# Hybrid gated-MLP and state-space block with Winograd matrix products

A Trainium2 kernel in Tile, and a series of changes to it. Each change is traced through the code, then its result is given.

The kernel projects a normalised 1024 × 1024 input through `w_in`, mostly one pair of 128-column blocks at a time. Each pair is seven Winograd products, and every fp32 operand is split into a high and a low F32R half, so one product is three groups of four matmuls into a PSUM bank. `pair` gathers the bank results into the SBUF tiles `c1` and `c2` with the Scalar and Vector engines and hands them to the callbacks `done1` and `done2`. Each product ends in `run_tasks`, which advances `slot` and runs the side work queued by `later`; the state-space steps, two further projections and the output projection follow. Tracked dependencies, the slots of each tag and the instructions pinned in program order decide what waits for what.

## The inputs

The reference program's inputs, by name, type and shape:

~~~text
x: float32 [1, 1024, 1024]
c: float32 [1, 1024]
ada_w: float32 [1, 1024, 3072]
ada_b: float32 [1, 3072]
norm_w: float32 [1, 1024]
w_in: float32 [1, 1024, 11296]
gm_ln_w: float32 [1, 1024]
gm_ln_b: float32 [1, 1024]
gm_ws: float32 [1, 8, 128, 128]
gm_bs: float32 [1, 8, 128]
conv_w: float32 [1, 4, 4096]
conv_b: float32 [1, 4096]
dt_bias: float32 [1, 32]
a_log: float32 [1, 32]
d_skip: float32 [1, 32]
ssm_norm_w: float32 [1, 2048]
w_proj_a: float32 [1, 1024, 1024]
w_proj_b: float32 [1, 2048, 1024]
w_out: float32 [1, 1024, 1024]
final_norm_w: float32 [1024]
~~~

## The kernel

This version passes the check below. Parts that the changes do not touch are left out, as marked.

~~~python
from contextlib import ExitStack
import concourse.bass as bass
import concourse.tile as tile
from concourse import mybir
from concourse._compat import with_exitstack
from concourse.masks import make_identity
F32 = mybir.dt.float32
F32R = mybir.dt.float32r
I32 = mybir.dt.int32
AF = mybir.ActivationFunctionType
ALU = mybir.AluOpType
PSUM = bass.MemoryType.PSUM
DRAM = bass.MemoryType.DRAM
P = 128
D = 1024
S = 1024
KT = D // P
NCH = S // P
NG = 8
HPG = 4
NH = 32
HD = 64
EPS = 1e-6
COL_U, COL_V, COL_ZG = 0, 1024, 2048
COL_Z = 3072
COL_XBC = 5120
COL_DT = 9216
COL_GA, COL_GB = 9248, 10272
# ... lines 29 to 35 left out
):
    nc = tc.nc
    V, A, G, PE = nc.vector, nc.scalar, nc.gpsimd, nc.tensor
# ... lines 39 to 42 left out
    dram = ctx.enter_context(tc.tile_pool(name="dram", bufs=1, space=DRAM))
    def dt_(shape, name):
        return dram.tile(shape, F32, name=name, tag=name)
# ... lines 46 to 54 left out
    wb_d = [dram.tile([P, 5, 2, 512], F32, name=f"wb_d{k}", tag=f"wb_d{k}") for k in range(KT)]
    s_d = [dt_([P, 4, 6, 256], f"s_d{g}") for g in range(NG)]
    const = ctx.enter_context(tc.tile_pool(name="const", bufs=1))
    def cst(shape, name, dt=F32):
        return const.tile(shape, dt, name=name, tag=name)
    pin = tc.keep_in_program_order
    def mm(acc, l, r, first=True, last=True):
        pin(PE.matmul(acc, l, r, start=first, stop=last))
    def tp(dst, src, idn):
        pin(PE.transpose(dst, src, idn))
    def f32(t):
        return t.bitcast(F32)
    def load(dst, src):
        pin(nc.sync.dma_start(dst, src))
    def store(dst, src):
        nc.scalar.dma_start(dst, src)
# ... lines 71 to 97 left out
    cd = cst([P, NCH * NH], "cd")
    ssq = cst([P, NG * NCH], "ssq")
    conv_wt = cwt.rearrange("p (k i) -> p k i", k=4)
    conv_bt = par2[:, 0:32]
    snw = par2[:, 32:48]
    lnw = par2[:, 48:56]
    lnb = par2[:, 56:64]
    hpool = tc.tile_pool(name="hpool", bufs=1, reuse_waits="tile")
    hp = hpool.__enter__()
    BN = ("b11", "t2", "t3", "t1", "t4", "b21", "b22")
    bop = {}
    for nm in BN:
        bop[nm] = [[hp.tile([P, 512], F32R, name=f"{nm}{v}{k}", tag=f"{nm}{v}{k}") for k in range(4)] for v in "hl"]
    KS = (0, 4, 1, 5, 2, 6, 3, 7)
    W0 = 288
    NB0 = 3
    ps0 = tc.tile_pool(name="ps0", bufs=1, space=PSUM)
    psum0 = ps0.__enter__()
    def ax(name, tag="pm"):
        return psum0.tile([P, 512], F32, name=name, tag=tag, bufs=1)
    hfs = {}
    def last_split(nm):
        hi, lo, t = bop[nm][0][3], bop[nm][1][3], hfs[{"t1": (3, 0), "t2": (7, 1), "t3": (3, 1), "t4": (7, 0)}[nm]]
        pin(A.copy(hi, t))
        pin(V.tensor_sub(lo, t, f32(hi)))
    w4pool = tc.tile_pool(name="w4pool", bufs=1, side="right", reuse_waits="tile")
    w4p = w4pool.__enter__()
    w4 = [w4p, 6]
    def wide(name, dt=F32):
        return w4[0].tile([P, S], dt, name=name, tag="w4", bufs=w4[1])
    with tc.tile_pool(name="p0", bufs=1, reuse_waits="tile") as p0:
        pxs = {(0, 0): ax("px0_0", "px")}
        pp = ax("pp")
        accw = [psum0.tile([P, 1024], F32, name=f"acc{i}", tag=f"acc{i}") for i in range(NB0)]
        accs = [[t[:, 0:512], t[:, 512:1024]] for t in accw]
        xt = [p0.tile([P, D], F32, name=f"x{t}", tag=f"x{t}") for t in range(NCH)]
        aw, wk = {}, {}
        pms, mds, hhs = {}, {}, {}
        def aw_tile(n):
            return p0.tile([P, KT, 2, P], F32, name=f"aw{n}", tag="aw", bufs=2)
        hf2 = {}
        def hf_tile(k, h):
            if k not in hf2:
                hf2[k] = wide(f"hf{k}")
            return hf2[k][:, h * 512 : (h + 1) * 512]
        aw[0] = aw_tile(0)
        hfs[0, 0] = hf_tile(0, 0)
        pk = p0.tile([P, P], F32, name="pk", tag="pk")
        V.memset(pk, 0.0)
        scz = p0.tile([P, KT, 32], F32, name="scz", tag="scz")
        V.memset(scz, 0.0)
        pkb = p0.tile([P, 2, P], F32, name="pkb", tag="pkb")
# ... lines 150 to 161 left out
        def load_w0(n):
            k = KS[n]
            raw = p0.tile([P, W0], F32, name=f"w0r{n}", tag="w0r", bufs=2)
            hi = p0.tile([P, W0], F32R, name=f"w0h{n}", tag="w0h", bufs=2)
            lo = p0.tile([P, W0], F32R, name=f"w0l{n}", tag="w0l", bufs=2)
            load(raw, w_in[k * P : (k + 1) * P, COL_DT : COL_DT + W0])
            wk[n] = (raw, hi, lo)
        def split_w0(n):
            raw, hi, lo = wk[n]
            pin(A.copy(hi, raw))
            pin(V.tensor_sub(lo, raw, f32(hi)))
        def load_x(ts):
            for t in ts:
                load(xt[t], x[t * P : (t + 1) * P, :])
# ... lines 176 to 186 left out
        def warm(n):
            for _ in range(n):
                mm(accs[2][1][:, 0:P], ident, ones)
# ... lines 190 to 197 left out
        def matvec(n):
# ... lines 199 to 203 left out
            row = p0.tile([P, 256], F32, name=f"row{n}", tag="row", bufs=2)
            pin(V.tensor_copy(row, pm[:, 0:256]) if n == 0 else A.copy(row, pm[:, 0:256]))
            mds[n] = row
        def modulation(n):
# ... lines 208 to 210 left out
            md = p0.tile([P, 2], F32, name=f"md{n}", tag="md", bufs=3)
# ... lines 212 to 215 left out
        def transposes(n, h):
            k = KS[n]
            px = pxs[n, h] if n + h == 0 else ax(f"px{n}_{h}", "px")
            for i in range(4):
                tp(px[:, i * P : (i + 1) * P], xt[4 * h + i][:, k * P : (k + 1) * P], ident)
            pxs[n, h] = px
# ... lines 222 to 240 left out
        def t_split(nm, k, t):
            hi, lo = bop[nm][0][k], bop[nm][1][k]
            A.copy(hi, t)
            V.tensor_sub(lo, t, f32(hi))
        def t_first(k):
            b11, b12 = hfs[k, 0], hfs[k, 1]
            V.tensor_sub(b11, b12, b11)
            t_split("t1", k, b11)
        def t_second(k):
            b11, b12, b22 = hfs[k, 0], hfs[k, 1], hfs[k + 4, 1]
            V.tensor_sub(b12, b22, b12)
            V.tensor_sub(b22, b22, b11)
        def t_third(k):
            b21, b22 = hfs[k + 4, 0], hfs[k + 4, 1]
            V.tensor_sub(b21, b21, b22)
            t_split("t2", k, b22)
        def t_parts(k):
            t_split("t3", k, hfs[k, 1])
            t_split("t4", k, hfs[k + 4, 0])
# ... lines 260 to 278 left out
        def halves(n):
            return (0, 1) if KS[n] < 4 else (1, 0)
        sq0 = p0.tile([P, NCH], F32, name="sq0", tag="sq0")
        rs = p0.tile([P, NCH], F32, name="rs", tag="rs")
        junk = p0.tile([P, D], F32, name="junk", tag="junk")
        def square(t):
            pin(A.activation(junk, xt[t], AF.Square, accum_out=sq0[:, t : t + 1]))
        def factors(b):
            bs = slice(4 * b, 4 * b + 4)
            pin(V.tensor_scalar(sq0[:, bs], sq0[:, bs], 1.0 / D, EPS, op0=ALU.mult, op1=ALU.add))
            pin(G.tensor_tensor(rs[:, bs], sq0[:, bs], nhalf[:, bs], op=ALU.pow))
        def normed(t, half, eng):
            part = xt[t][:, half * 512 : (half + 1) * 512]
            if eng is A:
                pin(A.mul(part, part, rs[:, t : t + 1]))
            else:
                pin(V.tensor_scalar_mul(part, part, rs[:, t : t + 1]))
# ... lines 296 to 364 left out
    wpool = tc.tile_pool(name="wpool", bufs=1, reuse_waits="tile")
    wp = wpool.__enter__()
    wspool = tc.tile_pool(name="wspool", bufs=1, reuse_waits="tile")
    wsp = wspool.__enter__()
    gmpool = tc.tile_pool(name="gmpool", bufs=1, side="right", reuse_waits="tile")
    gm = gmpool.__enter__()
    gxpool = tc.tile_pool(name="gxpool", bufs=1, side="right", reuse_waits="tile")
    gx = gxpool.__enter__()
    def first_gate(i):
        sg = wide(f"sg{i}")
        for h in range(2):
            pin(A.activation(sg[:, h * 512 : (h + 1) * 512], accs[i][h], AF.Tanh, scale=0.5))
        store(th_d[(i - 1) * P : i * P, :], sg)
    def first_dt():
        dtt = wide("dtt")[0:NH, :]
        for h in range(2):
            pin(V.tensor_copy(dtt[:, h * 512 : (h + 1) * 512], accs[0][h][0:NH, :]))
        store(dt_d, dtt)
    def bank(name):
        return psum.tile([P, 512], F32, name=name, tag="bk", bufs=8)
    tasks = []
    slot = [0]
    def later(delay, f, *a):
        tasks.append((slot[0] + delay, f, a))
    def run_tasks():
        slot[0] += 1
        due = [t for t in tasks if t[0] <= slot[0]]
        for t in due:
            tasks.remove(t)
            t[1](*t[2])
    def wt(name, tag, bufs, dt=F32R):
        return (wsp if tag == "ws" else wp).tile([P, 512], dt, name=name, tag=tag, bufs=bufs)
    def split(name, t, keep):
        hi, lo = wt(f"{name}h", "wh", 8), wt(f"{name}l", "wl", 8)
        keep(A.copy(hi, t))
        keep(V.tensor_sub(lo, t, f32(hi)))
        return hi, lo
    def pair_weights(name, c1, c2, pinned=False):
        a = {}
        for nm, col, k0 in (("11", c1, 0), ("21", c2, 0), ("22", c2, 4), ("12", c1, 4)):
            a[nm] = t = wt(f"a{nm}{name}", "ws", 8, F32)
            load(t.rearrange("p (k c) -> p k c", k=4),
                 w_in[k0 * P : (k0 + 4) * P, col : col + P].rearrange("(k p) c -> p k c", p=P))
        s1, s2, s4 = (wt(f"s{i}{name}", "ws", 8, F32) for i in (1, 2, 4))
        s3 = a["21"]
        parts = {"p1": a["11"], "p6": s2, "p7": s3, "p5": s1, "p4": a["22"], "p2": a["12"], "p3": s4}
        ops = {}
        def parts_of(*nms):
            for nm in nms:
                ops[nm] = split(f"{nm}{name}", parts[nm], pin if pinned else lambda i: i)
        if pinned:
            V.tensor_add(s1, s3, a["22"])
            V.tensor_sub(s2, s1, a["11"])
            parts_of("p1")
            last_split("t2")
            parts_of("p6")
            first_gate(2)
            last_split("t3")
            pin(V.tensor_sub(s3, a["11"], s3))
            parts_of("p7")
            first_gate(1)
            parts_of("p5")
            last_split("t4")
            first_dt()
            pin(V.tensor_sub(s4, a["12"], s2))
            parts_of("p4", "p2", "p3")
        else:
            G.tensor_add(s1, s3, a["22"])
            G.tensor_sub(s2, s1, a["11"])
            G.tensor_sub(s3, a["11"], s3)
            G.tensor_sub(s4, a["12"], s2)
            parts_of("p1", "p6", "p7", "p5", "p4", "p2", "p3")
        return ops
    def product(ps, l, bn, first=True):
        (lh, ll), (rh, rl) = l, bop[bn]
        for n, (lw, r) in enumerate(((lh, rh), (lh, rl), (ll, rh))):
            for k in range(4):
                pin(PE.matmul(ps, lw[:, k * P : (k + 1) * P], r[k], start=first and n + k == 0,
                              stop=n == 2 and k == 3, skip_group_check=not first))
        run_tasks()
    def pair(name, ops, done2, done1, after=None):
        keep = pin if after else lambda i: i
        after = after or (lambda n: None)
        pa, pb, pe, pc, pd = (bank(f"{n}{name}") for n in "abecd")
        product(pa, ops["p1"], "b11")
        c1 = wide(f"c1{name}")
        u2 = c1[:, 512:1024]
        with tc.high_priority():
            keep(A.copy(u2, pa))
        after(0)
        product(pb, ops["p6"], "t2")
        with tc.high_priority():
            keep(V.tensor_add(u2, u2, pb))
        after(1)
        c2 = wide(f"c2{name}")
        product(pe, ops["p7"], "t3")
        u3 = c2[:, 0:512]
        with tc.high_priority():
            keep(V.tensor_add(u3, u2, pe))
        after(2)
        product(pc, ops["p5"], "t1")
        with tc.high_priority():
            keep(V.tensor_add(c2[:, 512:1024], u3, pc))
        after(3)
        product(pd, ops["p4"], "t4")
        with tc.high_priority():
            keep(V.tensor_add(u3, u3, pd))
        after(4)
        done2(c2)
        product(pa, ops["p2"], "b21", False)
        with tc.high_priority():
            keep(A.copy(c1[:, 0:512], pa))
        product(pc, ops["p3"], "b22", False)
        with tc.high_priority():
            keep(V.tensor_add(u2, u2, pc))
        done1(c1)
    bsb = gm.tile([P, D], F32, name="bsb", tag="bsb")
    wst = gx.tile([P, NG, P], F32, name="wst", tag="wst")
    bst = gx.tile([P, NCH, NG, 6], F32, name="bst", tag="bst")
    mv = gx.tile([P, NCH, 2], F32, name="mv", tag="mv")
    vr = gx.tile([P, 3, NCH], F32, name="vr", tag="vr")
    def dt_part1():
        dtt = wide("dtt2")[0:NH, :]
        load(dtt, dt_d)
        sm1 = wide("sm1").rearrange("p (a n) -> p a n", a=4)
        sm2 = wide("sm2").rearrange("p (a n) -> p a n", a=4)
        later(2, dt_part1a, dtt, sm1, sm2)
    def dt_part1a(dtt, sm1, sm2):
        v3 = lambda t: t.rearrange("p (a b) -> p a b", a=NCH)
        bc = lambda t: t.unsqueeze(1).to_broadcast([P, NCH, NH])
        n = NCH * NH
        e, q, pl, dtr = (sm1[:, i] for i in range(4))
# ... lines 497 to 540 left out
    def dt_part3():
        act = wide("act")[0:NH, :]
        for q in range(2):
# ... lines 544 to 547 left out
            V.tensor_scalar_mul(act[:, q * 512 : (q + 1) * 512], pt[0:NH, :], -1.0)
        for g in range(NG):
            store(acs_d[g].rearrange("s h t -> h s t"),
                  act[HPG * g : HPG * (g + 1), :].rearrange("h (s t) -> h s t", s=4))
    def mix_weights():
        load(bsb, gm_bs.rearrange("g t -> (g t)").unsqueeze(0).to_broadcast([P, D]))
        wsn = wide("wsn").rearrange("p (g s) -> p g s", g=NG)
        load(wsn, gm_ws.rearrange("g t s -> t g s"))
        G.affine_select(out=wsn, in_=wsn, compare_op=ALU.is_ge, fill=0.0, base=0,
                        pattern=[[0, NG], [-1, P]], channel_multiplier=1)
        later(4, mix_weights2, wsn)
    def mix_weights2(wsn):
        for q in range(2):
            pw = bank(f"pw{q}")
            for i in range(4):
                tp(pw[:, i * P : (i + 1) * P], wsn[:, q * 4 + i, :], ident)
            V.tensor_copy(wst[:, q * 4 : q * 4 + 4, :], pw.rearrange("p (a b) -> p a b", a=4))
        later(3, mix_weights3)
    def mix_weights3():
        for q in range(2):
            pr = bank(f"prs{q}")
            mm(pr, ones, wst[:, q * 4 : q * 4 + 4, :].rearrange("p a b -> p (a b)"))
            for i in range(4):
                g = q * 4 + i
# ... lines 572 to 575 left out
    def gate_part(ks):
# ... lines 577 to 585 left out
        if ks[-1] == KT - 1:
            gb = gm.tile([P, D], F32, name="gb", tag="bsb")
# ... lines 588 to 598 left out
    def gated_weights(gb, k):
        w = wide(f"wog{k}")
        load(w, w_out[k * P : (k + 1) * P, :])
        G.tensor_mul(w, w, gb)
        store(wo_d[k], w)
    WB = {"p5": 0, "p7": 1, "p6": 2, "p3": 3, "p4": 4}
    quarters = [(k, j) for k in range(KT) for j in range(4)]
    wbr = {}
    def wb_load(i):
        k, j = quarters[i]
        wbr[i] = raw = pre.tile([P, 4, P], F32, name=f"wbr{i}", tag="wbr", bufs=2)
        for k0, t in ((k, raw[:, 0:4:3]), (k + KT, raw[:, 1:3])):
            load(t, w_proj_b[k0 * P : (k0 + 1) * P, :].rearrange("p (b j c) -> p j b c", b=2, j=4)[:, j])
    def wb_parts(i, name, at, n, t):
        hl = pre.tile([P, n, 2, P], F32R, name=f"{name}{i}", tag=name)
        A.copy(hl[:, :, 0], t)
        later(1, wb_low, i, hl, at, n, t)
    def wb_low(i, hl, at, n, t):
        k, j = quarters[i]
        V.tensor_sub(hl[:, :, 1], t, f32(hl[:, :, 0]))
        store(wb_d[k][:, at : at + n, :, j * P : (j + 1) * P], f32(hl))
    def wb_quarter(i):
        if i + 1 < len(quarters):
            wb_load(i + 1)
        wb_parts(i, "wba", 4, 1, wbr[i][:, 2:3])
        later(1, wb_sums, i)
# ... lines 625 to 633 left out
    def v_done(g):
        def done(cv):
            A.activation(cv, cv, AF.Gelu_apprx_tanh)
            vn = wide(f"vn{g}")
            later(3 if g < 6 else 2, v_natural, g, cv, vn, 0)
            later(4 if g < 6 else 3, v_natural, g, cv, vn, 1)
        return done
# ... lines 641 to 650 left out
    def v_stats():
        for ch in range(NCH):
            V.bn_aggr(mv[:, ch, :], bst[:, ch])
        V.tensor_scalar_add(vr[:, 0, :], mv[:, :, 1], EPS)
        rsqrt(vr[:, 1, :], vr[:, 0, :], vr[:, 2, :])
    vns = {}
    def mix_load(g):
        vns[g] = vn = wide(f"vm{g}")
        load(vn, v_d[g])
        for ch in range(NCH):
            cs = slice(ch * P, (ch + 1) * P)
            V.tensor_scalar(vn[:, cs], vn[:, cs], mv[:, ch, 0:1], vr[:, 1, ch : ch + 1],
                            op0=ALU.subtract, op1=ALU.mult)
    def mix(g):
# ... lines 665 to 676 left out
        vns[g] = ya
    def zg_done(g):
        def done(cz):
            th = wide(f"tz{g}")
            A.activation(th, cz, AF.Tanh, scale=0.5)
            V.scalar_tensor_tensor(cz, th, 1.0, cz, op0=ALU.add, op1=ALU.mult)
            V.scalar_tensor_tensor(vns[g], cz, 0.5, vns[g], op0=ALU.mult, op1=ALU.mult)
        return done
    def u_done(g):
        def done(cu):
            A.activation(cu, cu, AF.Gelu_apprx_tanh)
            G.tensor_mul(cu, cu, vns[g])
            store(ya_d[g], cu)
        return done
# ... lines 691 to 700 left out
    def z_done(g, j):
        def done(cz):
            A.activation(cz, cz, AF.Silu)
            store(s_d[g][:, :, 4 + j, :], cz.rearrange("p (s t) -> p s t", s=4))
        return done
    def gate_done(i):
        def done(cg):
            A.activation(cg, cg, AF.Tanh, scale=0.5)
            store(th_d[i * P : (i + 1) * P, :], cg)
        return done
    def gcol(i):
        return (COL_GA if i < 8 else COL_GB) + (i % 8) * P
# ... lines 713 to 716 left out
    for g in range(NG):
        convs.append((f"cb{g}", COL_XBC + (24 + g) * P, COL_XBC + (16 + g) * P,
                      conv_done(24 + g, g, 0), conv_done(16 + g, g, 1), None))
        convs.append((f"x{g}", COL_XBC + 2 * g * P, COL_XBC + (2 * g + 1) * P,
                      conv_done(2 * g, g, 2), conv_done(2 * g + 1, g, 3), None))
    light = []
    for g in range(NG):
        light.append((f"z{g}", COL_Z + 2 * g * P, COL_Z + (2 * g + 1) * P, z_done(g, 0), z_done(g, 1), None))
    gpairs = []
    for i in range(2, 16, 2):
        gpairs.append((f"g{i}", gcol(i), gcol(i + 1), gate_done(i), gate_done(i + 1), None))
    for g in range(NG):
        jobs.append(convs.pop(0))
        jobs.append((f"uz{g}", COL_U + g * P, COL_ZG + g * P, u_done(g), zg_done(g), g))
    light = [p for q in zip(light, gpairs[:5] + [None] * 3) for p in q if p]
    n_l = len(light)
    while convs or light:
        if convs:
            jobs.append(convs.pop(0))
        take = 2 if len(light) > len(convs) else 1
        for _ in range(take if convs or len(light) < 3 else len(light)):
            if light:
                jobs.append(light.pop(0))
    tail = gpairs[5:]
    def fac(t, g, s):
        return t.rearrange("p (c h) -> p c h", h=NH)[:, 2 * s : 2 * s + 2, HPG * g : HPG * (g + 1)]
    NSET = 5
    nstep, nst = [0], [0]
    class Group:
        def __init__(self, g):
            self.g, self.pre, self.st, self.yz, self.y = g, {}, None, {}, {}
        def fetch(self, s):
            g, nm = self.g, f"{self.g}_{s}"
            n = nstep[0] % NSET
            nstep[0] += 1
            pool, b = (p2r, 2) if n < 2 else (p2q, NSET - 2)
            dcy = pool.tile([P, HPG, 2, P], F32, name=f"dcy{nm}", tag="dcy", bufs=b)
            load(dcy.rearrange("p h i l -> p (h i l)"),
                 acs_d[g, s].rearrange("h t -> (h t)").unsqueeze(0).to_broadcast([P, HPG * 256]))
            sl = pool.tile([P, 6, 256], F32, name=f"sl{nm}", tag="sl", bufs=b)
            load(sl, s_d[g][:, s])
            if n < 2:
                ea = p2r.tile([P, 2, 256], F32, name=f"ea{nm}", tag="ea", bufs=2)
            else:
                ea = turn(ea_r, f"ea{nm}", F32).rearrange("p (j t) -> p j t", j=2)
            self.pre[s] = (sl, dcy, ea)
        def decay(self, s):
            g = self.g
            sl, dcy, ea = self.pre[s]
            for hh in range(2):
                A.activation(ea[hh * HD : (hh + 1) * HD],
                             dcy.rearrange("p (j e) i l -> p e j (i l)", e=2)[hh * HD : (hh + 1) * HD, hh], AF.Exp)
            d8 = dcy.rearrange("p h i l -> p (h i) l")
            G.affine_select(out=d8, in_=d8, compare_op=ALU.is_ge, fill=-1e30, base=0,
# ... lines 771 to 775 left out
        def prep(self, s):
# ... lines 777 to 787 left out
            for v, f in (("xd", dthq), ("xe", dde)):
                t = p2x.tile([P, 512], F32, name=f"{v}{nm}", tag=v, bufs=3)
# ... lines 790 to 794 left out
            bn = p2x.tile([P, 256], F32, name=f"bn{nm}", tag="bn", bufs=3)
            A.copy(bn, pc[:, 256:512])
            self.pre[s] = (sl, dcy, bn, xs[0], xs[1], ea)
        def front(self, s):
# ... lines 799 to 812 left out
            for i in range(2 if s < NCH // 2 - 1 else 1):
                pool, tag, b = st_r[nst[0] % 4 if nst[0] % 4 < 3 else 2]
                nst[0] += 1
                s2 = pool.tile([P, 512 if pool is hp else 256], F32, name=f"st{nm}_{i}", tag=tag, bufs=b)[:, 0:256]
# ... lines 817 to 835 left out
        def evacuate(self, s, yi, yn):
            g, nm = self.g, f"{self.g}_{s}"
            sl, ea = self.pre[s][0], self.pre[s][5]
            if s % 2 == 0:
                self.yz[s // 2] = p2r.tile([P, 2, 512], F32, name=f"yz{nm}", tag="w4", bufs=4)
# ... lines 841 to 848 left out
            G.tensor_add(y1[:, :, t0:], y1[:, :, t0:], m[:, :, t0:])
            G.tensor_mul(yz, y1, sl[:, 4:6])
        def post(self, q):
            g = self.g
            for j in range(2):
                store(yb_d[2 * g + j][:, q * 512 : (q + 1) * 512], self.yz[q][:, j])
            yz = self.yz[q]
            if g < NG - 2 or q == 0:
                later(5, self.squares, yz, [yz[:, j] for j in range(2)])
                later(17, self.post2, q, yz[:, 0])
            else:
                sq = [turn(r, f"sq{g}", F32) for r in (y1_r, ym_r)]
                later(1, self.squares, yz, sq, pin)
                later(9, self.post2, q, sq[0])
        def squares(self, yz, sq, keep=lambda i: i):
            for j in range(2):
                keep(A.activation(sq[j], yz[:, j], AF.Square))
            keep(G.tensor_add(sq[0], sq[0], sq[1]))
        def post2(self, q, sq):
            g = self.g
            pq = bank(f"pq{g}_{q}")
            for i in range(4):
                mm(pq[:, i : i + 1], sq[:, i * P : (i + 1) * P], ones[:, 0:1])
            V.tensor_scalar(ssq[:, g * NCH + q * 4 : g * NCH + q * 4 + 4], pq[:, 0:4], 1.0 / 256, EPS,
                            op0=ALU.mult, op1=ALU.add)
            if q == 1:
                c8 = slice(g * NCH, (g + 1) * NCH)
                G.tensor_tensor(ssq[:, c8], ssq[:, c8], nhalf, op=ALU.pow)
                if g < NG - 2:
                    later(8, self.post3)
        def post3(self):
            g = self.g
            pr = rows_bank[0](f"pr{g}")
            tp(pr[0:NCH, 0:P], ssq[:, g * NCH : (g + 1) * NCH], ident)
            row = (cwt, tri)[g % 2][0:NCH, :]
            V.tensor_copy(row, pr[0:NCH, 0:P])
            store(rs_d[g].rearrange("o (c p) -> (o c) p", p=P), row)
# ... lines 886 to 889 left out
    def fetch(n):
        while done_f[0] < min(n, len(order)):
            g, s = order[done_f[0]]
            groups[g].fetch(s)
            done_f[0] += 1
    def decays(n):
        while done_d[0] < min(n, len(order)):
            g, s = order[done_d[0]]
            groups[g].decay(s)
            done_d[0] += 1
    def start_ssd():
        fetch(2)
        for n in range(2):
            later(3, decays, n + 1)
            g, s = order[n]
            later(12 + n, groups[g].prep, s)
    def stats():
        v_stats()
        mix_load(0)
    later(216, dt_part1)
    later(9, mix_weights)
    for i in range(4):
        later(145 + 14 * i, gate_part, [2 * i, 2 * i + 1])
    yas, was, war, ya_raw, ya_tags = [], {}, {}, {}, {}
    room = [f"{nm}{v}{k}" for nm in BN for v in "hl" for k in range(4)]
    def take(name, tag=None, dt=F32R):
        return hp.tile([P, 512], dt, name=name, tag=tag or room.pop(0))
    def ring(n):
        return [room.pop(0) for _ in range(n)], [0]
    def turn(r, name, dt=F32R):
        tags, at = r
        at[0] += 1
        return take(name, tags[(at[0] - 1) % len(tags)], dt)
    def ya_load(k):
        ya_tags[k] = tags = [room.pop(0) for _ in range(4)]
        yh, yl = ([take(f"y{v}{k}{i}", tags[2 * n + i]) for i in range(2)] for n, v in enumerate("hl"))
        for i in range(2):
            load(f32(yl[i]), ya_d[k][:, i * 512 : (i + 1) * 512])
        ya_raw[k] = yh, yl
    def ya_operand(k):
        yh, yl = ya_raw[k]
        for i in range(2):
            pin(A.copy(yh[i], f32(yl[i])))
            pin(V.tensor_sub(yl[i], f32(yl[i]), f32(yh[i])))
        yas.append((yh, yl))
# ... lines 935 to 949 left out
    def beside(n):
# ... lines 951 to 953 left out
        elif n == 1:
            for r, c in ((war_r, 2), (wah_r, 2), (wal_r, 2)):
                r.append(ring(c))
            wa_load(0)
            more = [room.pop(0) for _ in range(2)]
            room.extend(more)
        elif n < 5:
            ya_load(2 * n - 2)
            ya_load(2 * n - 1)
        if n == 4:
# ... lines 964 to 966 left out
            for k in range(2, 6):
                ya_operand(k)
    todo = jobs + tail
    held = []
    NPRE = 22
    pre = None
    ops = pair_weights(*todo[0][:3], pinned=True)
    ps0.__exit__(None, None, None)
    ps1 = tc.tile_pool(name="ps1", bufs=1, space=PSUM, reuse_waits="tile")
    psum = ps1.__enter__()
    p2r = None
    for n, (name, _, _, d1, d2, g) in enumerate(todo):
        if n == 4:
            later(5, stats)
        if n == NPRE:
            gxpool.__exit__(None, None, None)
            prepool = tc.tile_pool(name="prepool", bufs=1, side="right", reuse_waits="tile")
            pre = prepool.__enter__()
            wb_load(0)
            for i in range(len(quarters)):
                later(2 + 4 * i, wb_quarter, i)
        if n == len(jobs):
            while tasks:
                run_tasks()
            prepool.__exit__(None, None, None)
            gmpool.__exit__(None, None, None)
            w4pool.__exit__(None, None, None)
            p2rpool = tc.tile_pool(name="p2r", bufs=1, side="right", reuse_waits="tile")
            p2r = p2rpool.__enter__()
            w4[:] = [p2r, 4]
        if n + 1 < len(todo):
            nxt = pair_weights(*todo[n + 1][:3])
        if n + 2 == len(todo):
            wspool.__exit__(None, None, None)
            p2xpool = tc.tile_pool(name="p2x", bufs=1, side="right", reuse_waits="tile")
            p2x = p2xpool.__enter__()
            start_ssd()
        if g is not None:
            later(1, mix, g)
            if g + 1 < NG:
                later(7, mix_load, g + 1)
        if n + 1 == len(todo):
            pair(name, ops, lambda t: held.append((d2, t)), lambda t: held.append((d1, t)), beside)
        else:
            pair(name, ops, d2, d1)
        ops = nxt
    wpool.__exit__(None, None, None)
    p2qpool = tc.tile_pool(name="p2q", bufs=1, side="right", reuse_waits="tile")
    p2q = p2qpool.__enter__()
    def proj_a():
        for dd in range(KT):
            if dd + 2 < KT:
                wa_load(dd + 2)
            ths, pms = [], []
            for h in range(2):
                th = turn(tha_r, f"tha{dd}_{h}", F32)
                load(th, th_d[dd * P : (dd + 1) * P, h * 512 : (h + 1) * 512])
                ths.append(th)
                pms.append(bank(f"pma{dd}_{h}"))
            for k in range(KT):
                wh, wl = was[dd][k // 4]
                yh, yl = yas[k]
                ks = slice(k % 4 * P, (k % 4 + 1) * P)
                for n, (lw, r) in enumerate(((wh, yh), (wh, yl), (wl, yh))):
                    for h in range(2):
                        mm(pms[h], lw[:, ks], r[h], k + n == 0, k == KT - 1 and n == 2)
                    yield
                if k == 1 and dd + 1 < KT:
                    wa_block(dd + 1)
            keep = pin if dd == KT - 1 else lambda i: i
            for h in range(2):
                keep(V.scalar_tensor_tensor(ths[h], ths[h], 1.0, pms[h], op0=ALU.add, op1=ALU.mult))
            for h in range(2):
                keep(nc.scalar.dma_start(mt_d[dd][:, h * 512 : (h + 1) * 512], ths[h]))
# ... lines 1041 to 1051 left out
    decays(3)
    for f, t in held:
        f(t)
    decays(4)
    fill = proj_a()
    left = [3 * KT * KT]
    def draw(n):
        for _ in range(n):
            left[0] -= next(fill, 1) is None
    def item(f, s):
        with tc.high_priority():
            f(s)
        run_tasks()
    def step(n, *fs):
        for f in fs:
            item(getattr(groups[order[n][0]], f), order[n][1])
    for n in range(2):
        step(n, "front")
        draw(10)
    for n in range(len(order)):
        if n > 1:
            step(n, "front")
            draw(10 if n == 2 else 4 + n % 2)
        step(n, "back")
        if n + 2 < len(order):
            step(n + 2, "prep")
        fetch(n + 6)
        decays(n + 4)
    while tasks:
        draw(2)
        run_tasks()
    room.extend(ea_r[0] + [st_r[0][1]])
    room.extend(tag for k in range(KT - 2) for tag in ya_tags[k])
    draw(left[0] - 5)
    def banks(name, c):
        return [psb.tile([P, 512], F32, name=f"{name}{j}", tag=f"b{c}{j}") for j in range(4)]
    big_r = [0]
    def big(name, dt=F32):
        pool, tag, b = ((p2r, "dcy", 2), (p2q, "dcy", 3), (p2q, "dcy", 3), (p2q, "dcy", 3), (p2r, "w4", 4),
                        (p2r, "w4", 4), (p2r, "dcy", 2), (p2r, "w4", 4), (p2r, "w4", 4))[big_r[0] % 9]
        big_r[0] += 1
        return pool.tile([P, S], dt, name=name, tag=tag, bufs=b)
    tags_of = {}
    def slot_tile(name, dt=F32):
        tag = room.pop(0)
        t = hp.tile([P, 512], dt, name=name, tag=tag)
        tags_of[name] = tag
        return t
    def give(name):
        room.append(tags_of.pop(name))
    n_gate = [0]
    def gate_slot(name):
        n_gate[0] += 1
        pool, tag, b = ((p2x, "xd", 3), (p2x, "xe", 3), (p2r, "ea", 2), (p2x, "xd", 3), (p2x, "xe", 3), (p2x, "xd", 3),
                        (p2x, "xe", 3), (p2r, "ea", 2))[n_gate[0] % 8]
        return pool.tile([P, 512], F32, name=name, tag=tag, bufs=b)
    first, rest = room[:3], room[10:21]
    del room[10:21], room[:3]
    rb_r, bh_r, bl_r = (([first[n]] + [rest.pop(0) for _ in range(c)], [0]) for n, c in enumerate((3, 4, 4)))
    yt, rbs = {}, {}
    def y_load(n, h):
        hs = slice(h * 512, (h + 1) * 512)
        if n % 2 == 0:
            rbs[n // 2, h] = rb = turn(rb_r, f"rb{n}_{h}", F32)
            load(rb, rs_d[n // 2][:, hs].to_broadcast([P, 512]))
        yt[n, h] = t = slot_tile(f"yn{n}_{h}")
        load(t, yb_d[n][:, hs])
    def y_norm(n, h):
        t = yt[n, h]
        V.scalar_tensor_tensor(t, t, snw[:, n : n + 1], rbs[n // 2, h], op0=ALU.mult, op1=ALU.mult)
# ... lines 1122 to 1124 left out
    def loads(u):
        nm, k = units[u]
        if nm in fresh:
            n, h = fresh[nm]
            y_load(n + k, h)
        aops[u] = t = big(f"{nm}a{k}", F32R).rearrange("p (v c) -> p v c", v=2)
        if nm in WB:
            load(f32(t), wb_d[k][:, WB[nm]])
        else:
            raws[u] = raw = gate_slot(f"{nm}r{k}")
            n = k if nm == "p1" else KT + k
            load(raw, w_proj_b[n * P : (n + 1) * P, 0:512])
    def operands(u):
        nm, k = units[u]
        if nm in fresh:
            n, h = fresh[nm]
            y_norm(n + k, h)
        b11, b12 = yt[k, 0], yt.get((k, 1))
        b21, b22 = yt.get((KT + k, 0)), yt.get((KT + k, 1))
        t = {"p1": b11, "p2": b21, "p5": b12, "p3": b22, "p6": b12, "p7": b11, "p4": b21}[nm]
        if nm == "p5":
            V.tensor_sub(b12, b12, b11)
        elif nm == "p6":
            V.tensor_sub(b12, b22, b12)
            give(f"yn{KT + k}_1")
        elif nm == "p7":
            V.tensor_sub(b11, b12, b11)
        hi, lo = turn(bh_r, f"{nm}bh{k}"), turn(bl_r, f"{nm}bl{k}")
        keep = pin if u < 4 else lambda i: i
        keep(A.copy(hi, t))
        keep(V.tensor_sub(lo, t, f32(hi)))
        bops[u] = hi, lo
        if nm not in WB:
            a, raw = aops[u], raws.pop(u)
            keep(A.copy(a[:, 0], raw))
            keep(V.tensor_sub(a[:, 1], raw, f32(a[:, 0])))
        if nm == "p6":
            V.tensor_sub(b21, b21, b12)
        elif nm == "p7":
            give(f"yn{k}_0")
            give(f"yn{k}_1")
        elif nm == "p4":
            give(f"yn{KT + k}_0")
    def multiply(u, ps):
        nm, k = units[u]
        first = nm in ("p1", "p2", "p5")
        a, (bh, bl) = aops.pop(u), bops.pop(u)
        for j in range(4):
            js = slice(j * P, (j + 1) * P)
            for n, (v, r) in enumerate(((0, bh), (0, bl), (1, bh))):
                pin(PE.matmul(ps[j], a[:, v, js], r, start=first and n + k == 0, stop=n == 2 and k == KT - 1,
                              skip_group_check=not first))
    gates = {}
    def gate_load(b, h):
        hs = slice(h * 512, (h + 1) * 512)
        th, ma = gate_slot(f"tg{b}_{h}"), gate_slot(f"ma{b}_{h}")
        load(th, th_d[(KT + b) * P : (KT + b + 1) * P, hs])
        load(ma, mt_d[b][:, hs])
        gates[b, h] = th, ma
    mhl = {}
    places = []
    def m_slot(name):
        if m_sl:
            if not places:
                pool, b = m_sl.pop(0)
                t = pool.tile([P, 3, 512], F32R, name=f"m{name}", tag="sl", bufs=b)
# ... lines 1191 to 1194 left out
    GATES = {"p5": (0, 0), "p6": (0, 1), "p7": (4, 1), "p4": (4, 0)}
    def merged(b, h, c, name):
        th, ma = gates.pop((b, h))
        V.scalar_tensor_tensor(th, th, 1.0, c, op0=ALU.add, op1=ALU.mult)
        V.tensor_add(th, th, ma)
        hi, lo = m_slot(f"mh{b}_{h}"), m_slot(f"ml{b}_{h}")
        if name:
            give(name)
        A.copy(hi, th)
        V.tensor_sub(lo, th, f32(hi))
        mhl[b, h] = hi, lo
    LEAD, LOAD = 4, 6
    def ahead(u):
        if u + LOAD < len(units):
            loads(u + LOAD)
        if u + LEAD < len(units):
            operands(u + LEAD)
    for u in range(LOAD):
        loads(u)
        if u > 1:
            operands(u - 2)
    draw(left[0] + 1)
    room.extend(tag for k in (KT - 2, KT - 1) for tag in ya_tags[k])
    for tags, _ in (war_r[0], wah_r[0], wal_r[0], tha_r, y1_r, ym_r):
        room.extend(tags)
    ps1.__exit__(None, None, None)
    ps3 = tc.tile_pool(name="ps3", bufs=1, space=PSUM, reuse_waits="tile")
    psb = ps3.__enter__()
    wo, wor = {}, {}
    KO = (4, 5, 6, 7, 0, 1, 2, 3)
    def wo_load(k):
        wor[k] = [[slot_tile(f"wo{v}{k}_{c}", F32R) for v in "hl"] for c in range(2)]
        for c in range(2):
            load(f32(wor[k][c][1]), wo_d[k][:, c * 512 : (c + 1) * 512])
    def wo_parts(k):
        for hi, lo in wor[k]:
            A.copy(hi, f32(lo))
            V.tensor_sub(lo, f32(lo), f32(hi))
        wo[k] = wor.pop(k)
    psx = psy = None
    sums, more = [], []
    for u, (nm, k) in enumerate(units):
        if k == 0:
            if nm == "p1":
                psy = banks("yp2", "y")
                psx = banks("x", "x")
                rows_bank[0] = lambda name: psy[int(name[2:]) - 6]
            elif nm == "p5":
                psy = banks(f"y{nm}", "y")
            elif nm == "p6":
                room.extend(rb_r[0])
            ps = psy if nm in ("p2", "p5", "p3") else psx
        multiply(u, ps)
        ahead(u)
        if nm == "p1" and k in (4, 5):
            groups[NG - 6 + k].post3()
        if k % 2 and nm in GATES:
            gate_load(GATES[nm][0] + k // 2, GATES[nm][1])
        if nm in ("p7", "p4") and k % 2 == 0:
            n = k // 2 + (4 if nm == "p4" else 0)
            kept = 2 * (16 - len(mhl)) - len(places) - 3 * len(m_sl)
            if len(room) >= 4 + kept and len(wor) + len(wo) < KT:
                wo_load(KO[len(wor) + len(wo)])
        if nm == "p4" and k % 2 and wor:
            wo_parts(next(iter(wor)))
        if k % 2 and more and nm not in ("p2", "p5"):
            merged(*more.pop(0))
        if k == KT - 1:
            for j in range(4):
                with tc.high_priority():
                    if nm == "p1":
                        t = slot_tile(f"c11_{j}")
                        A.copy(t, psx[j])
                        more.append((j, 0, t, f"c11_{j}"))
                    elif nm == "p2":
                        V.tensor_add(more[j][2], more[j][2], psy[j])
                    elif nm in ("p5", "p3"):
                        t = slot_tile(f"{nm}_{j}")
                        A.copy(t, psy[j])
                        sums.append(t)
                    elif nm == "p6":
                        V.tensor_add(sums[4 + j], sums[4 + j], psx[j])
                        more.append((j, 1, sums[4 + j], f"p3_{j}"))
                    elif nm == "p7":
                        V.tensor_add(sums[j], sums[j], psx[j])
                        more.append((4 + j, 1, sums[j], f"p5_{j}"))
                    elif nm == "p4":
                        merged(4 + j, 0, psx[j], None)
    room.extend(bh_r[0] + bl_r[0])
# ... lines 1284 to 1289 left out
    ps4 = ctx.enter_context(tc.tile_pool(name="ps4", bufs=1, space=PSUM, reuse_waits="tile"))
    def pj_tile(name):
        return ps4.tile([P, 1024], F32, name=name, tag="pj", bufs=2)
    def one(name):
        return ps4.tile([P, 512], F32, name=name, tag="one", bufs=4)
    def inv_root(sq):
        y, t, v = sq[:, 2:3], sq[:, 3:4], sq[:, 1:2]
        V.tensor_scalar(t, sq[:, 0:1], 1.0 / D, EPS, op0=ALU.mult, op1=ALU.add)
# ... lines 1298 to 1303 left out
    def out_product(ps, t, k, c, cs):
        tsl = slice(t % 4 * P, (t % 4 + 1) * P)
        for a, b in ((0, 0), (0, 1), (1, 0)):
            mm(ps, mhl[k, t // 4][a][:, tsl], wo[k][c][b][:, cs], k == KO[0] and a + b == 0, k == KO[-1] and a == 1)
    xrs = {}
    def ask_x(t):
        xrs[t] = p2q.tile([P, S], F32, name=f"xr{t}", tag="dcy", bufs=3)
        load(xrs[t], x[t * P : (t + 1) * P, :])
# ... lines 1312 to 1314 left out
    fnw = p2r.tile([P, D], F32, name="fnw", tag="w4", bufs=4)
# ... lines 1316 to 1321 left out
    for n, t in enumerate(tiles):
# ... lines 1323 to 1326 left out
        r = p2r.tile([P, S], F32, name=f"r{t}", tag="dcy", bufs=2)
# ... lines 1328 to 1361 left out
_INS = ["x", "c", "ada_w", "ada_b", "norm_w", "w_in", "gm_ln_w", "gm_ln_b", "gm_ws", "gm_bs", "conv_w", "conv_b",
        "dt_bias", "a_log", "d_skip", "ssm_norm_w", "w_proj_a", "w_proj_b", "w_out", "final_norm_w"]
_OUTS = [((1, 1024, 1024), "float32")]
def kernel(**inputs):
# ... lines 1366 to 1372 left out
    for name in _INS:
        a = _np.ascontiguousarray(inputs[name])
        arrays[f"in_{name}_dram"] = a
        args.append(nc.dram_tensor(f"in_{name}_dram", a.shape, _mybir.dt.from_np(a.dtype), kind="ExternalInput").ap())
    for i, (shape, dtype) in enumerate(_OUTS):
        dt = _mybir.dt.from_np(_np.dtype(dtype))
        args.append(nc.dram_tensor(f"out_{i}_dram", shape, dt, kind="ExternalOutput").ap())
# ... lines 1380 to 1385 left out
~~~

## The check

Each version is built for the chip and then run in the instruction-level simulator with its race detector on. The run must end, and the outputs must be finite and agree with the reference within bounds. A version can fail by a data race (a PSUM bank conflict among them), a semaphore race, a deadlock, NaN or inf, wrong values, a read of memory that it has not written, or a refusal by the build. The simulator fills memory that was never written with NaN and refuses most reads of bytes that still belong to an earlier tile. Tile gives a tile its slot at its first write; tiles of one tag take their slots in the order in which the code first writes them, while other ready work may be reordered; a deadlock over slots is found when the kernel is built.

## Change 1, to the kernel above

~~~diff
--- before.py
+++ after.py
@@ -104,7 +104,7 @@
     lnb = par2[:, 56:64]
     hpool = tc.tile_pool(name="hpool", bufs=1, reuse_waits="tile")
     hp = hpool.__enter__()
-    BN = ("b11", "t2", "t3", "t1", "t4", "b21", "b22")
+    BN = ("b11", "b21", "t2", "t1", "t3", "b22", "t4")
     bop = {}
     for nm in BN:
         bop[nm] = [[hp.tile([P, 512], F32R, name=f"{nm}{v}{k}", tag=f"{nm}{v}{k}") for k in range(4)] for v in "hl"]
@@ -415,25 +415,26 @@
         if pinned:
             V.tensor_add(s1, s3, a["22"])
             V.tensor_sub(s2, s1, a["11"])
-            parts_of("p1")
+            parts_of("p1", "p2")
             last_split("t2")
             parts_of("p6")
             first_gate(2)
+            parts_of("p5")
             last_split("t3")
             pin(V.tensor_sub(s3, a["11"], s3))
             parts_of("p7")
             first_gate(1)
-            parts_of("p5")
+            pin(V.tensor_sub(s4, a["12"], s2))
+            parts_of("p3")
             last_split("t4")
+            parts_of("p4")
             first_dt()
-            pin(V.tensor_sub(s4, a["12"], s2))
-            parts_of("p4", "p2", "p3")
         else:
             G.tensor_add(s1, s3, a["22"])
             G.tensor_sub(s2, s1, a["11"])
             G.tensor_sub(s3, a["11"], s3)
             G.tensor_sub(s4, a["12"], s2)
-            parts_of("p1", "p6", "p7", "p5", "p4", "p2", "p3")
+            parts_of("p1", "p2", "p6", "p5", "p7", "p3", "p4")
         return ops
     def product(ps, l, bn, first=True):
         (lh, ll), (rh, rl) = l, bop[bn]
@@ -445,41 +446,38 @@
     def pair(name, ops, done2, done1, after=None):
         keep = pin if after else lambda i: i
         after = after or (lambda n: None)
-        pa, pb, pe, pc, pd = (bank(f"{n}{name}") for n in "abecd")
-        product(pa, ops["p1"], "b11")
-        c1 = wide(f"c1{name}")
-        u2 = c1[:, 512:1024]
-        with tc.high_priority():
-            keep(A.copy(u2, pa))
+        def out(f, *a):
+            with tc.high_priority():
+                keep(f(*a))
+        px = bank(f"x{name}")
+        product(px, ops["p1"], "b11")
+        c1 = first_c1 if name == "v0" else wide(f"c1{name}")
+        out(A.copy, c1[:, 0:512], px)
         after(0)
-        product(pb, ops["p6"], "t2")
-        with tc.high_priority():
-            keep(V.tensor_add(u2, u2, pb))
+        pz = bank(f"z{name}")
+        product(pz, ops["p2"], "b21")
+        out(V.tensor_add, c1[:, 0:512], c1[:, 0:512], pz)
         after(1)
+        product(px, ops["p6"], "t2", False)
+        out(A.copy, c1[:, 512:1024], px)
+        after(2)
+        py = bank(f"y{name}")
+        product(py, ops["p5"], "t1")
         c2 = wide(f"c2{name}")
-        product(pe, ops["p7"], "t3")
-        u3 = c2[:, 0:512]
-        with tc.high_priority():
-            keep(V.tensor_add(u3, u2, pe))
-        after(2)
-        product(pc, ops["p5"], "t1")
-        with tc.high_priority():
-            keep(V.tensor_add(c2[:, 512:1024], u3, pc))
+        out(A.copy, c2[:, 512:1024], py)
         after(3)
-        product(pd, ops["p4"], "t4")
-        with tc.high_priority():
-            keep(V.tensor_add(u3, u3, pd))
+        product(px, ops["p7"], "t3", False)
+        out(V.tensor_add, c2[:, 512:1024], c2[:, 512:1024], px)
         after(4)
+        product(py, ops["p3"], "b22", False)
+        out(V.tensor_add, c1[:, 512:1024], c1[:, 512:1024], py)
+        done1(c1)
+        product(px, ops["p4"], "t4", False)
+        out(A.copy, c2[:, 0:512], px)
         done2(c2)
-        product(pa, ops["p2"], "b21", False)
-        with tc.high_priority():
-            keep(A.copy(c1[:, 0:512], pa))
-        product(pc, ops["p3"], "b22", False)
-        with tc.high_priority():
-            keep(V.tensor_add(u2, u2, pc))
-        done1(c1)
     bsb = gm.tile([P, D], F32, name="bsb", tag="bsb")
-    wst = gx.tile([P, NG, P], F32, name="wst", tag="wst")
+    first_c1 = gx.tile([P, S], F32, name="c1v0", tag="wst")
+    wst = None
     bst = gx.tile([P, NCH, NG, 6], F32, name="bst", tag="bst")
     mv = gx.tile([P, NCH, 2], F32, name="mv", tag="mv")
     vr = gx.tile([P, 3, NCH], F32, name="vr", tag="vr")
@@ -557,6 +555,8 @@
                         pattern=[[0, NG], [-1, P]], channel_multiplier=1)
         later(4, mix_weights2, wsn)
     def mix_weights2(wsn):
+        nonlocal wst
+        wst = gx.tile([P, NG, P], F32, name="wst", tag="wst")
         for q in range(2):
             pw = bank(f"pw{q}")
             for i in range(4):
@@ -727,7 +727,7 @@
         gpairs.append((f"g{i}", gcol(i), gcol(i + 1), gate_done(i), gate_done(i + 1), None))
     for g in range(NG):
         jobs.append(convs.pop(0))
-        jobs.append((f"uz{g}", COL_U + g * P, COL_ZG + g * P, u_done(g), zg_done(g), g))
+        jobs.append((f"uz{g}", COL_ZG + g * P, COL_U + g * P, zg_done(g), u_done(g), g))
     light = [p for q in zip(light, gpairs[:5] + [None] * 3) for p in q if p]
     n_l = len(light)
     while convs or light:
@@ -984,7 +984,7 @@
             pre = prepool.__enter__()
             wb_load(0)
             for i in range(len(quarters)):
-                later(2 + 4 * i, wb_quarter, i)
+                later(2 + 40 * i // 10, wb_quarter, i)
         if n == len(jobs):
             while tasks:
                 run_tasks()
@@ -994,6 +994,8 @@
             p2rpool = tc.tile_pool(name="p2r", bufs=1, side="right", reuse_waits="tile")
             p2r = p2rpool.__enter__()
             w4[:] = [p2r, 4]
+            early = [[p2r.tile([P, w], F32, name=f"{t}{m}", tag=t, bufs=2) for m in range(2)]
+                     for t, w in (("sl", 6 * 256), ("dcy", HPG * 256))]
         if n + 1 < len(todo):
             nxt = pair_weights(*todo[n + 1][:3])
         if n + 2 == len(todo):
~~~

The change reorders the seven products of `pair` onto the banks `px`, `pz` and `py`, calls `done1` before `done2`, swaps the columns and callbacks of the `uz` jobs, and places `c1v0` under tag `wst`. Two things are to be checked: whether each sum read from `px` and `py` between `start=False` products is what `c1` and `c2` need, and whether every reader of `c1v0` precedes `wst` in their shared slot.

`px`, `pz` and `py` are [P, 512] F32, one 2 KiB bank each. The Trainium skill's PSUM page confines a start's clear to the bank written, so the starts of `p2` on `pz` and `p5` on `py` leave `px` accumulating. With `first=False` no matmul starts: `px` holds p1, p1+p6, p1+p6+p7, then p1+p6+p7+p4, and `py` holds p5, then p5+p3. Each `out` read is traced before the next product on its bank, and that product waits for it. `c1` gets p1+p2 and p1+p6+p5+p3; `c2` gets p1+p6+p7+p4 and p1+p6+p7+p5, the four Winograd blocks. `BN` lists the operands in the new product order, so `room` still offers the tags of finished products first.

`done1(c1)` of `v0` follows the sixth product, at slot 6, and `v_done` queues `v_natural` at most four slots on, by slot 10. `mix_weights` runs at 9 and `mix_weights2` at 13, where `wst` is created and first written. The tag's single slot passes on after those reads, none of which needs `wst`.

For `uz`, `done1` is now `zg_done` and runs before `done2`, `u_done`, so `vns[g]` is gated when read.

Verdict: it passes the check.

Result: the version passed the check.

## Change 2, on top of change 1

~~~diff
--- before.py
+++ after.py
@@ -394,11 +394,6 @@
             t[1](*t[2])
     def wt(name, tag, bufs, dt=F32R):
         return (wsp if tag == "ws" else wp).tile([P, 512], dt, name=name, tag=tag, bufs=bufs)
-    def split(name, t, keep):
-        hi, lo = wt(f"{name}h", "wh", 8), wt(f"{name}l", "wl", 8)
-        keep(A.copy(hi, t))
-        keep(V.tensor_sub(lo, t, f32(hi)))
-        return hi, lo
     def pair_weights(name, c1, c2, pinned=False):
         a = {}
         for nm, col, k0 in (("11", c1, 0), ("21", c2, 0), ("22", c2, 4), ("12", c1, 4)):
@@ -407,28 +402,41 @@
                  w_in[k0 * P : (k0 + 4) * P, col : col + P].rearrange("(k p) c -> p k c", p=P))
         s1, s2, s4 = (wt(f"s{i}{name}", "ws", 8, F32) for i in (1, 2, 4))
         s3 = a["21"]
-        parts = {"p1": a["11"], "p6": s2, "p7": s3, "p5": s1, "p4": a["22"], "p2": a["12"], "p3": s4}
+        parts = {"p1": a["11"], "p2": a["12"], "p6": s2, "p5": s1, "p7": s3, "p3": s4, "p4": a["22"]}
         ops = {}
         def parts_of(*nms):
             for nm in nms:
-                ops[nm] = split(f"{nm}{name}", parts[nm], pin if pinned else lambda i: i)
+                if nm not in ops:
+                    ops[nm] = wt(f"{nm}{name}h", "wh", 8), wt(f"{nm}{name}l", "wl", 8)
+                (hi, lo), t, keep = ops[nm], parts[nm], pin if pinned else lambda i: i
+                keep(A.copy(hi, t))
+                keep(V.tensor_sub(lo, t, f32(hi)))
         if pinned:
             V.tensor_add(s1, s3, a["22"])
             V.tensor_sub(s2, s1, a["11"])
+            for nm in parts:
+                ops[nm] = wt(f"{nm}{name}h", "wh", 8), wt(f"{nm}{name}l", "wl", 8)
             parts_of("p1", "p2")
             last_split("t2")
             parts_of("p6")
             first_gate(2)
-            parts_of("p5")
-            last_split("t3")
-            pin(V.tensor_sub(s3, a["11"], s3))
-            parts_of("p7")
             first_gate(1)
-            pin(V.tensor_sub(s4, a["12"], s2))
-            parts_of("p3")
-            last_split("t4")
-            parts_of("p4")
             first_dt()
+            def stage(n):
+                if n == 0:
+                    parts_of("p5")
+                    last_split("t3")
+                elif n == 1:
+                    pin(V.tensor_sub(s3, a["11"], s3))
+                    parts_of("p7")
+                elif n == 2:
+                    pin(V.tensor_sub(s4, a["12"], s2))
+                    parts_of("p3")
+                elif n == 3:
+                    last_split("t4")
+                    parts_of("p4")
+                    seconds.append(pair_weights(*todo[1][:3]))
+            ops["after"] = stage
         else:
             G.tensor_add(s1, s3, a["22"])
             G.tensor_sub(s2, s1, a["11"])
@@ -967,7 +975,7 @@
             for k in range(2, 6):
                 ya_operand(k)
     todo = jobs + tail
-    held = []
+    held, seconds = [], []
     NPRE = 22
     pre = None
     ops = pair_weights(*todo[0][:3], pinned=True)
@@ -996,7 +1004,7 @@
             w4[:] = [p2r, 4]
             early = [[p2r.tile([P, w], F32, name=f"{t}{m}", tag=t, bufs=2) for m in range(2)]
                      for t, w in (("sl", 6 * 256), ("dcy", HPG * 256))]
-        if n + 1 < len(todo):
+        if 0 < n < len(todo) - 1:
             nxt = pair_weights(*todo[n + 1][:3])
         if n + 2 == len(todo):
             wspool.__exit__(None, None, None)
@@ -1010,8 +1018,8 @@
         if n + 1 == len(todo):
             pair(name, ops, lambda t: held.append((d2, t)), lambda t: held.append((d1, t)), beside)
         else:
-            pair(name, ops, d2, d1)
-        ops = nxt
+            pair(name, ops, d2, d1, ops.get("after"))
+        ops = nxt if n else seconds.pop()
     wpool.__exit__(None, None, None)
     p2qpool = tc.tile_pool(name="p2q", bufs=1, side="right", reuse_waits="tile")
     p2q = p2qpool.__enter__()
~~~

The change moves part of the first pair's weight splits, and the building of the second pair's weights, into a `stage` callback run between the first pair's products. Two things are to be checked: whether every operand a product of the first pair reads is written before that product, and whether the `w4` slots can hold the `hfs` tiles for the later `last_split` calls beside `sg2`, `sg1`, `dtt` and `c2`.

Before the first product the pinned branch writes `p1`, `p2` and `p6` and completes `t2`, which serve products one to three. `after(n)` is `stage(n)`. `stage(0)`, after product one, writes `p5` and completes `t3`; the fourth product reads `p5`. `stage(1)` writes `p7` for the fifth, `stage(2)` writes `p3` for the sixth, and `stage(3)` completes `t4` and writes `p4` for the seventh. `stage(3)` also fills `seconds` before `seconds.pop()`, and iterations from `n` = 1 build `todo[n + 1]`, so every pair's weights are built once.

`last_split("t3")` reads `hfs[3, 1]` in `hf3`, and `last_split("t4")` reads `hfs[7, 0]` in `hf7`, so two of the six `w4` slots stay held into the stages. `sg2`, `sg1` and `dtt` take three and are released by their stores, which need no product. `c2` takes the sixth; `c1v0` lies in `gx`. None of these four first writes needs `hf3` or `hf7` released. The three readers of `accs` still stand before `ps0.__exit__`, ahead of every `ps1` bank.

Verdict: it passes the check.

Result: the version passed the check.

## Change 3, to the kernel above

~~~diff
--- before.py
+++ after.py
@@ -422,10 +422,10 @@
             last_split("t3")
             pin(V.tensor_sub(s3, a["11"], s3))
             parts_of("p7")
+            first_dt()
             first_gate(1)
             parts_of("p5")
             last_split("t4")
-            first_dt()
             pin(V.tensor_sub(s4, a["12"], s2))
             parts_of("p4", "p2", "p3")
         else:
@@ -858,12 +858,12 @@
                 later(17, self.post2, q, yz[:, 0])
             else:
                 sq = [turn(r, f"sq{g}", F32) for r in (y1_r, ym_r)]
-                later(1, self.squares, yz, sq, pin)
-                later(9, self.post2, q, sq[0])
-        def squares(self, yz, sq, keep=lambda i: i):
+                later(1, self.squares, yz, sq)
+                later(8, self.post2, q, sq[0])
+        def squares(self, yz, sq):
             for j in range(2):
-                keep(A.activation(sq[j], yz[:, j], AF.Square))
-            keep(G.tensor_add(sq[0], sq[0], sq[1]))
+                A.activation(sq[j], yz[:, j], AF.Square)
+            G.tensor_add(sq[0], sq[0], sq[1])
         def post2(self, q, sq):
             g = self.g
             pq = bank(f"pq{g}_{q}")
@@ -1054,10 +1054,9 @@
         f(t)
     decays(4)
     fill = proj_a()
-    left = [3 * KT * KT]
     def draw(n):
         for _ in range(n):
-            left[0] -= next(fill, 1) is None
+            next(fill, None)
     def item(f, s):
         with tc.high_priority():
             f(s)
@@ -1080,9 +1079,17 @@
     while tasks:
         draw(2)
         run_tasks()
-    room.extend(ea_r[0] + [st_r[0][1]])
-    room.extend(tag for k in range(KT - 2) for tag in ya_tags[k])
-    draw(left[0] - 5)
+    for _ in fill:
+        pass
+    for tags, _ in (ea_r, y1_r, ym_r):
+        room.extend(tags)
+    room.append(st_r[0][1])
+    room.extend(tag for k in range(KT) for tag in ya_tags[k])
+    for tags, _ in (war_r[0], wah_r[0], wal_r[0], tha_r):
+        room.extend(tags)
+    ps1.__exit__(None, None, None)
+    ps3 = tc.tile_pool(name="ps3", bufs=1, space=PSUM, reuse_waits="tile")
+    psb = ps3.__enter__()
     def banks(name, c):
         return [psb.tile([P, 512], F32, name=f"{name}{j}", tag=f"b{c}{j}") for j in range(4)]
     big_r = [0]
@@ -1105,9 +1112,10 @@
         pool, tag, b = ((p2x, "xd", 3), (p2x, "xe", 3), (p2r, "ea", 2), (p2x, "xd", 3), (p2x, "xe", 3), (p2x, "xd", 3),
                         (p2x, "xe", 3), (p2r, "ea", 2))[n_gate[0] % 8]
         return pool.tile([P, 512], F32, name=name, tag=tag, bufs=b)
-    first, rest = room[:3], room[10:21]
-    del room[10:21], room[:3]
-    rb_r, bh_r, bl_r = (([first[n]] + [rest.pop(0) for _ in range(c)], [0]) for n, c in enumerate((3, 4, 4)))
+    first, rest = room[2:8], room[12:23]
+    room[2:8], room[12:23] = [], []
+    rb_r, bh_r, bl_r = ((first[2 * n : 2 * n + 2] + [rest.pop(0) for _ in range(c)], [0]) for n, c in enumerate((2, 3, 3)))
+    room.extend(rest)
     yt, rbs = {}, {}
     def y_load(n, h):
         hs = slice(h * 512, (h + 1) * 512)
@@ -1150,14 +1158,13 @@
         elif nm == "p7":
             V.tensor_sub(b11, b12, b11)
         hi, lo = turn(bh_r, f"{nm}bh{k}"), turn(bl_r, f"{nm}bl{k}")
-        keep = pin if u < 4 else lambda i: i
-        keep(A.copy(hi, t))
-        keep(V.tensor_sub(lo, t, f32(hi)))
+        A.copy(hi, t)
+        V.tensor_sub(lo, t, f32(hi))
         bops[u] = hi, lo
         if nm not in WB:
             a, raw = aops[u], raws.pop(u)
-            keep(A.copy(a[:, 0], raw))
-            keep(V.tensor_sub(a[:, 1], raw, f32(a[:, 0])))
+            A.copy(a[:, 0], raw)
+            V.tensor_sub(a[:, 1], raw, f32(a[:, 0]))
         if nm == "p6":
             V.tensor_sub(b21, b21, b12)
         elif nm == "p7":
@@ -1213,13 +1220,6 @@
         loads(u)
         if u > 1:
             operands(u - 2)
-    draw(left[0] + 1)
-    room.extend(tag for k in (KT - 2, KT - 1) for tag in ya_tags[k])
-    for tags, _ in (war_r[0], wah_r[0], wal_r[0], tha_r, y1_r, ym_r):
-        room.extend(tags)
-    ps1.__exit__(None, None, None)
-    ps3 = tc.tile_pool(name="ps3", bufs=1, space=PSUM, reuse_waits="tile")
-    psb = ps3.__enter__()
     wo, wor = {}, {}
     KO = (4, 5, 6, 7, 0, 1, 2, 3)
     def wo_load(k):
@@ -1236,10 +1236,8 @@
     for u, (nm, k) in enumerate(units):
         if k == 0:
             if nm == "p1":
-                psy = banks("yp2", "y")
                 psx = banks("x", "x")
-                rows_bank[0] = lambda name: psy[int(name[2:]) - 6]
-            elif nm == "p5":
+            elif nm in ("p2", "p5"):
                 psy = banks(f"y{nm}", "y")
             elif nm == "p6":
                 room.extend(rb_r[0])
@@ -1247,6 +1245,7 @@
         multiply(u, ps)
         ahead(u)
         if nm == "p1" and k in (4, 5):
+            rows_bank[0] = lambda name: psb.tile([P, 512], F32, name=name, tag="by0")
             groups[NG - 6 + k].post3()
         if k % 2 and nm in GATES:
             gate_load(GATES[nm][0] + k // 2, GATES[nm][1])
@@ -1257,17 +1256,16 @@
                 wo_load(KO[len(wor) + len(wo)])
         if nm == "p4" and k % 2 and wor:
             wo_parts(next(iter(wor)))
-        if k % 2 and more and nm not in ("p2", "p5"):
+        if k % 2 and more and nm != "p5":
             merged(*more.pop(0))
         if k == KT - 1:
             for j in range(4):
                 with tc.high_priority():
-                    if nm == "p1":
+                    if nm == "p2":
                         t = slot_tile(f"c11_{j}")
-                        A.copy(t, psx[j])
+                        V.tensor_copy(t, psx[j])
+                        V.tensor_add(t, t, psy[j])
                         more.append((j, 0, t, f"c11_{j}"))
-                    elif nm == "p2":
-                        V.tensor_add(more[j][2], more[j][2], psy[j])
                     elif nm in ("p5", "p3"):
                         t = slot_tile(f"{nm}_{j}")
                         A.copy(t, psy[j])
~~~

The change finishes `proj_a` and opens `ps3` before the first `loads` of the `w_proj_b` projection, rebuilds the rings taken from `room`, delays the `c11_` copies to the end of `p2`, and drops several pins. Two things are to be checked: whether each tag ends in exactly one of `rb_r`, `bh_r`, `bl_r` and `room`, and whether `post3`'s rows under tag `by0` are read before `yp20` takes that bank.

`first, rest = room[2:8], room[12:23]` copies positions 2–7 and 12–22. The next line assigns from left to right: `room[2:8]` is emptied first and shortens the list by six, so `room[12:23]` then removes what stood at 18–28. Positions 12–17 are now both in `rest` and in `room`, and 23–28 are in neither. `rb_r` holds positions 2, 3, 12, 13, while `room` begins 0, 1, 8, 9, 10, 11, 12, 13.

Under `by0` the two `post3` rows are written at units 4 and 5 and read by `V.tensor_copy`; `yp20` is first written at unit 8 and waits for those reads, so that place holds.

Unit `p1` reads `yt[k, 0]`, so `y_load` pops one tag for each of (0, 0) to (7, 0), and `yn7_0` gets position 13. The fourth `rb_r` turn, `rb6_0`, holds that tag, with `bufs=1`. The load of `yn7_0` waits for `rb6_0`; `rb6_0` is held until `y_norm(7, 0)` has read it, and `y_norm(7, 0)` needs `yn7_0` loaded. The doubled tags in `bh_r` and `bl_r` are popped only later.

Verdict: it deadlocks.

Result: the version deadlocked.

~~~text
DeadlockException: Deadlock detected!
Tile yn7_0_11503 (needed by I-11504, InstDMACopy from kernel.py::68) is waiting for a slot of tag 'b11l1' of pool 'hpool' (bufs=1); all of that tag's slots are held by rb6_0_11477.
If the tiles on a line above must be live at the same time, raise bufs= for their tag or give some of them another tag.
  line 1378, in kernel: with _tile.TileContext(nc, schedule_with_timeline_sim=True) as tc:
~~~

## Change 4, to the kernel above

~~~diff
--- before.py
+++ after.py
@@ -727,7 +727,7 @@
         gpairs.append((f"g{i}", gcol(i), gcol(i + 1), gate_done(i), gate_done(i + 1), None))
     for g in range(NG):
         jobs.append(convs.pop(0))
-        jobs.append((f"uz{g}", COL_U + g * P, COL_ZG + g * P, u_done(g), zg_done(g), g))
+        jobs.append((f"uz{g}", COL_ZG + g * P, COL_U + g * P, zg_done(g), u_done(g), g))
     light = [p for q in zip(light, gpairs[:5] + [None] * 3) for p in q if p]
     n_l = len(light)
     while convs or light:
~~~

The change swaps the two column blocks of each `uz` job, together with their callbacks, so that the `COL_ZG` block comes first and the `COL_U` block second. Two things are to be checked: whether each callback still receives the `c1` or `c2` tile computed from its own columns, and whether `zg_done(g)` has multiplied the gate into `vns[g]` before `u_done(g)` reads it, given the order in which `pair` calls `done2` and `done1`.

A job unpacks as `(name, _, _, d1, d2, g)` and is passed as `pair(name, ops, d2, d1)`, so `done2` is `u_done(g)` and `done1` is `zg_done(g)`. `pair_weights` takes "11" and "12" from the first column block, now `COL_ZG`, and "21" and "22" from the second, `COL_U`. `c1` is therefore the gate block and goes to `zg_done`; `c2` is the `u` block and goes to `u_done`. The first place holds.

`later(1, mix, g)` leaves `vns[g] = ya` after the pair's first product. `pair` calls `done2(c2)` after the fifth product and `done1(c1)` after the seventh. `u_done` comes first: `G.tensor_mul(cu, cu, vns[g])` reads the ungated tile, and `store(ya_d[g], cu)` sends the result out. Only then does `zg_done` write `cz` times 0.5 times `vns[g]` back into `vns[g]`. Dependency tracking keeps this traced order, so the write waits for the read.

There is no race and nothing is unwritten, but for all eight groups `ya_d[g]` lacks the gate factor. `ya_load` carries it into `proj_a`, so the output is wrong.

Verdict: it gives wrong values.

Result: the version gave wrong values.

~~~text
output 0 (1, 1024, 1024): relative error 7.715e-01 (under 2e-2 is asked for); farthest at (0, 584, 195): -3.5791068077087402 for 6.1519246101379395
~~~
